# A change to a kernel

A Trainium2 kernel in raw Bass. Each change is traced through the code before it is run; then its result is given, and at the end why.

## The inputs

From the reference program:

~~~python
D_MODEL = 1024
BATCH = 1
SEQ = 512
DEPTH = 2
N_MIXERS = 2
EPS = 1e-6
SSM_EXPAND = 2
SSM_D_INNER = SSM_EXPAND * D_MODEL
SSM_HEAD_DIM = 64
SSM_HEADS = SSM_D_INNER // SSM_HEAD_DIM
SSM_GROUPS = 8
SSM_HEADS_PER_GROUP = SSM_HEADS // SSM_GROUPS
SSM_STATE = 128
SSM_CONV = 4
SSM_CHUNK = 128
SSM_BC_DIM = SSM_GROUPS * SSM_STATE
SSM_CONV_DIM = SSM_D_INNER + 2 * SSM_BC_DIM
SSM_IN_DIM = SSM_D_INNER + SSM_CONV_DIM + SSM_HEADS
ATT_HEAD_DIM = 64
ATT_Q_HEADS = D_MODEL // ATT_HEAD_DIM
ATT_KV_HEADS = 4
ATT_GQA = ATT_Q_HEADS // ATT_KV_HEADS
ATT_WIDTH = ATT_Q_HEADS * ATT_HEAD_DIM
ATT_KV_WIDTH = ATT_KV_HEADS * ATT_HEAD_DIM
ATT_IN_DIM = 2 * ATT_WIDTH + 2 * ATT_KV_WIDTH
WINDOW = 128
ATT_BLOCK = 128
ROPE_THETA = 500000.0
ROPE_DIM = ATT_HEAD_DIM // 4
N_SSM_LAYERS = (DEPTH + 1) // 2
N_ATT_LAYERS = DEPTH // 2
CHUNK = 64
D_CONV = D_MODEL // 2
N_CONV_GROUPS = 4
CONV_WIDTH = 31
D_POOL = D_MODEL // 2
POOL_WINDOWS = (2, 4, 8, 16)
HG_HEADS = 8
HG_DV = HG_DK
def setup_inputs(seed=0):
    out = dict(first_inputs(seed))
    for name, value in second_inputs(seed + 1).items():
        if name != "x":
            out[name + "_2"] = value
    return out
def setup_inputs(seed=0):
    import zlib
    import numpy as np
    out = dict(_drawn_inputs(seed))
    spreads = {}
    factors = {'att_sinks': 6.453,
     'cp_dw_b_2': 8.0,
     'cp_ln_g_2': 3.464,
     'cp_ln_b_2': 8.0,
     'cp_pool_scale_2': 2.769,
     'hg_gn_g_2': 3.843}
    for name, (base, spread) in spreads.items():
        noise = np.random.default_rng([zlib.crc32(name.encode()), seed]).standard_normal(out[name].shape)
        drawn = base * np.exp(spread * noise) if base else spread * noise
        out[name] = __import__('jax').numpy.asarray(drawn.astype(out[name].dtype))
    for name, factor in factors.items():
        out[name] = (out[name] * factor).astype(out[name].dtype)
    return out
~~~

## The kernel

This version passes the check below. Parts that the changes do not touch are left out, as marked.

~~~python
from contextlib import ExitStack
import concourse.bass as bass
import numpy as np
from concourse import mybir
ALU = mybir.AluOpType
ACT = mybir.ActivationFunctionType
AX = mybir.AxisListType
F32 = mybir.dt.float32
F32R = mybir.dt.float32r
I32 = mybir.dt.int32
U32 = mybir.dt.uint32
P = 128
# ... lines 13 to 15 left out
NCH = L // P
# ... lines 17 to 21 left out
HD = 64
SB0, SC0, SDT0 = 2 * SI, 2 * SI + 1024, 2 * SI + 2048
TAPS = 4
KVH = 4
CW = 31
# ... lines 27 to 32 left out
HP = P // 2
# ... lines 34 to 36 left out
LEAD = {"ssm": 2, "att": 2, "cp": 2, "up0": 1, "hg": 1, "up1": 1}
HALVES = 4
HALF = KT * UC // 2
NEG = -1.0e30
MAGIC = 1.5 * 2.0 ** 23
N_PAR = 19
# ... lines 43 to 50 stand in the diff
def shape_constants():
    i = np.arange(P)
    c = np.zeros((P, C_N), np.float32)
    c[:, C_ID:C_ID + P] = np.eye(P)
# ... lines 55 to 64 stand in the diff
    inv = np.float32(500000.0) ** (-np.arange(0, 16, 2, dtype=np.float32) / np.float32(16))
    c[:, C_INV] = [inv[d % 64 % 8] if d % 64 < 16 else 0.0 for d in i]
    m = np.zeros((P, len(LEVELS) * HP + P), np.float32)
    for n, w in enumerate(LEVELS):
# ... lines 69 to 74 left out
PI_BELOW = 3.1415925
# ... lines 76 to 81 left out
class Unit:
    def __init__(self, w, pieces, k0, kt, tiles, first, last):
        self.w, self.pieces, self.k0, self.kt = w, pieces, k0, kt
        self.tiles, self.first, self.last = tiles, first, last
        self.cols = max(c + n for c, _, n in pieces)
def plan(w):
    units, phases = [], {}
    state = {"tile": 0}
    def add(name, weight, columns, shares):
        u0, t0 = len(units), state["tile"]
        n = sum(x[2] for x in columns) // P
        tiles = list(range(t0, t0 + n))
        for j, (k0, kt) in enumerate(shares):
            units.append(Unit(weight, columns, k0, kt, tiles, j == 0, j == len(shares) - 1))
        state["tile"] += n
        lo, hi, a, b = phases.get(name, (u0, None, t0, None))
# ... lines 98 to 115 left out
    for h in range(KVH):
        add("att", w["att_in"], [(0, h * UC, UC)], whole)
        add("att", w["att_in"], [(0, D + h * HD, HD), (HD, D + 256 + h * HD, HD)], whole)
        add("att", w["att_in"], [(0, D + 512 + h * UC, UC)], whole)
# ... lines 120 to 133 left out
def build(nc, x, positions, pre_norm, post_norm, ssm_w_in, ssm_conv_w, ssm_conv_b, ssm_dt_bias,
# ... lines 135 to 143 left out
    for u in units:
        for t in u.tiles:
# ... lines 146 to 148 left out
    def tiles_of(name):
        return range(phases[name][2], phases[name][3])
# ... lines 151 to 164 left out
    for name, count in (("pre0", KT), ("y", 16), ("pre1", KT), ("att", KT), ("pre2", KT), ("cp", KT),
# ... lines 166 to 170 left out
    with ExitStack() as ctx:
        def sb(name, shape, dt=F32):
            return ctx.enter_context(nc.sbuf_tensor(name, shape, dt))
        def sem(name):
            return ctx.enter_context(nc.semaphore(name))
        cst = sb("cst", [P, C_N])
# ... lines 177 to 205 left out
        ident = cst[:, C_ID:C_ID + P]
# ... lines 207 to 216 left out
        xdt = R.take("m_xdt", [P, NCH, HPG * HD])
        xde = R.take("m_xde", [P, NCH - 1, HPG * HD])
        Bt = R.take("m_Bt", [P, NCH - 1, P])
        cbm = R.take("m_cbm", [P, NCH, P])
        G = R.take("m_G", [P, HPG, L])
        EC = R.take("m_EC", [P, HPG, L])
        Hs = R.take("m_Hs", [P, NCH - 1, HPG * HD])
# ... lines 224 to 239 left out
        cosT = R.take("a_cos", [P, L])
        sinT = R.take("a_sin", [P, L])
        qraw = R.take("a_qraw", [P, 2, L])
        kvraw = R.take("a_kvraw", [P, L])
        qr = R.take("a_qr", [P, 2, 2, L])
        kd = R.take("a_kd", [P, 2, 2, L])
        vt = R.take("a_vt", [P, 2, NCH, HD])
        rtmp = R.take("a_rtmp", [P, 2, L])
# ... lines 248 to 284 left out
        SM = R.take("h_sm", [P, 2, L])
# ... lines 286 to 293 left out
        mp = [ctx.enter_context(nc.psum_tensor(f"mp{i}", [P, L], F32)) for i in range(4)]
# ... lines 295 to 317 left out
        bc_ready, e_ready, seg_ready, dec_ready, gc_ready = (sem(s) for s in (
            "bc_ready", "e_ready", "seg_ready", "dec_ready", "gc_ready"))
        st_ready, h_ready, y_ready, y_read, yg_ready, gsq_ready = (sem(s) for s in (
# ... lines 321 to 328 stand in the diff
        shifts_landed = [sem(f"shifts_landed{t}") for t in range(4)]
        poolw_landed, conv_ready, mean_ready, centred, lsq_ready, var_ready = (sem(s) for s in (
            "poolw_landed", "conv_ready", "mean_ready", "centred", "lsq_ready", "var_ready"))
# ... lines 332 to 349 left out
        def tile_taken(eng, t):
            eng.wait_ge(bank_read[t % 4], t // 4 + 1)
        def out_tile(name, k):
            return phases[name][2] + k
        in_names = ["ssm", "att", "cp", "up0", "hg", "up1"]
# ... lines 355 to 357 left out
        def x_wait(eng, v, k):
            if v <= 2:
                eng.wait_ge(x_tile, KT * v + k + 1)
            else:
                tile_taken(eng, out_tile(out_names[v - 1], k))
        norm_cols = (P_PRE, P_PRE + KT, P_MIX, P_FFN, P_MIX + KT, P_FFN + KT, P_FINAL)
        block = ctx.enter_context(nc.Block())
        def load_norms(eng):
            def rows(r0, n, src):
                eng.dma_start(prow[r0:r0 + n, 2, :], src).then_inc(norm_landed, 16)
            rows(0, 16, pre_norm.rearrange("l (t p) -> (l t) p", p=P))
            rows(16, 16, post_norm.rearrange("l (t p) -> (l t) p", p=P))
            rows(32, 32, ssm_conv_b.rearrange("l (t p) -> (l t) p", p=P))
            rows(64, 16, ssm_gate_norm.rearrange("l (t p) -> (l t) p", p=P))
            rows(80, 16, norm_mix.rearrange("l (t p) -> (l t) p", p=P))
            rows(96, 16, norm_ffn.rearrange("l (t p) -> (l t) p", p=P))
            rows(112, 8, final_g.rearrange("(t p) -> t p", p=P))
            rows(120, 8, hg_gn_g.rearrange("l (t p) -> (l t) p", p=P))
        def load_parameters(eng):
            def load(dst, src):
                eng.dma_start(dst, src).then_inc(par_landed, 16)
            def rows(s, r0, n, src):
                load(prow[r0:r0 + n, s, :], src)
            load(cst[:, C_ID + P:], shape_const[:, C_ID + P:])
            rows(0, 0, P, ssm_conv_w.rearrange("o k (t p) -> (o k t) p", p=P))
# ... lines 383 to 387 left out
            rows(3, 0, 4, cp_dw_b.rearrange("l (t p) -> (l t) p", p=P))
            rows(3, 4, 4, cp_ln_g.rearrange("l (t p) -> (l t) p", p=P))
            rows(3, 8, 4, cp_ln_b.rearrange("l (t p) -> (l t) p", p=P))
            rows(3, 12, 4, cp_pool_scale.rearrange("l (t p) -> (l t) p", p=P))
            rows(3, 16, 16, hg_lb_logits.rearrange("l (t p) -> (l t) p", p=P))
# ... lines 393 to 396 left out
        def _(sp):
            def load_x(i):
                cols = slice(i * 2 * P, (i + 1) * 2 * P)
# ... lines 400 to 402 left out
            for q, (u, i) in enumerate(halves):
# ... lines 404 to 415 left out
                dst = stage[:, s, 0:(kb - ka) * un.cols].rearrange("p (k n) -> p k n", k=kb - ka)
                for c, n0, w in un.pieces:
                    src = un.w[(un.k0 + ka) * P:(un.k0 + kb) * P, n0:n0 + w].rearrange("(k p) n -> p k n", p=P)
                    sp.dma_start(dst[:, :, c:c + w], src).then_inc(landed[s], 16)
# ... lines 420 to 433 left out
        def _(pool):
            count = [0] * HALVES
            for q, (u, i) in enumerate(halves):
                un, s = units[u], q % HALVES
                ka, kb = rows_of(u, i)
                part = slice(0, (kb - ka) * un.cols)
# ... lines 440 to 459 left out
                for v, name in ((1, "att"), (2, "cp")):
# ... lines 461 to 464 left out
        def _(pe):
# ... lines 466 to 477 left out
            def granules(name, hi, lo, split, lead=0, after_first=None, ahead=None):
                u0, u1, t0, _ = phases[name]
                for k in range(KT if lead else 0):
# ... lines 481 to 483 left out
                    for u in range(u0, u0 + lead):
# ... lines 485 to 487 left out
                        for m, t in enumerate(units[u].tiles):
                            if k == 0 and t >= 4:
                                pe.wait_ge(bank_read[t % 4], t // 4)
                            cols = slice(m * P, (m + 1) * P)
# ... lines 492 to 495 left out
                            if k == KT // 2 - 1 and t == units[u].tiles[-1]:
# ... lines 497 to 499 left out
                            if k == KT - lead and t == t0 and after_first:
# ... lines 501 to 503 left out
                for u in range(u0 + lead, u1):
                    un = units[u]
                    for m, t in enumerate(un.tiles):
# ... lines 507 to 511 left out
                        for k in range(un.kt):
# ... lines 513 to 517 left out
                            if t == t0:
                                pe.wait_ge(split_done, split(kk) + 1)
                            cols = slice(m * P, (m + 1) * P)
# ... lines 521 to 526 left out
                            if k == un.kt // 2 - 1 and m == len(un.tiles) - 1:
# ... lines 528 to 533 left out
            def run(gran, n=None):
                if n is None:
                    for _ in gran:
                        pass
                else:
                    for _ in range(n):
                        next(gran, None)
# ... lines 541 to 553 left out
            def turn_rows(slots):
                for s in slots:
                    rows = 48 if s == 3 else P
                    mm = pe.transpose(mp[0][:, s * P:s * P + rows], prow[0:rows, s, :], ident[0:rows, 0:rows])
# ... lines 558 to 564 left out
            def mamba():
                gran = h_granules("ssm", "pre0", LEAD["ssm"], lambda: sum_squares(pre_round[0]),
                                  lambda k: turn_x(k + 3))
                run(gran, 6)
# ... lines 569 to 572 left out
                def turn_dt():
                    pe.wait_ge(dt_v, DT_V)
                    for i, src in enumerate((acs, dtmp[6], dtmp[8])):
                        for c in range(NCH):
                            mm = pe.transpose(mp[2][:, (i * NCH + c) * SH:(i * NCH + c + 1) * SH],
                                              src[:, c * P:(c + 1) * P], ident[0:SH, 0:SH])
                    mm.then_inc(dt_turned, 1)
                def turn_and_cb(g):
# ... lines 581 to 595 left out
                    for c in range(NCH):
                        s = slice(c * P, (c + 1) * P)
# ... lines 598 to 608 left out
                def states(g):
# ... lines 610 to 612 left out
                    for c in range(NCH - 1):
                        dst = mp[2][:, c * 256:(c + 1) * 256] if c < 2 else mp[3][:, 0:256]
                        mm = pe.matmul(dst, Bt[:, c, :], xde[:, c, :], start=True, stop=True)
                    mm.then_inc(st_ready, 1)
                def y_tile(g, t):
# ... lines 618 to 621 left out
                    for c in range(NCH):
                        s = slice(c * P, (c + 1) * P)
                        for j in range(2):
                            h = 2 * t + j
                            mm = pe.matmul(mp[t][j * HD:(j + 1) * HD, s], xdt[:, c, h * HD:(h + 1) * HD], G[:, h, s],
                                           start=True, stop=(c == 0))
                        for j in range(2 if c else 0):
                            h = 2 * t + j
                            mm = pe.matmul(mp[t][j * HD:(j + 1) * HD, s], Hs[:, c - 1, h * HD:(h + 1) * HD],
# ... lines 631 to 634 left out
                for g in range(SG + 1):
                    def mix(slot):
# ... lines 637 to 643 left out
                        elif slot == 1:
                            spread(p, 0)
                            spread(p, 1)
                        elif slot == 2:
# ... lines 648 to 650 left out
                        elif slot == 4:
                            y_tile(p, 0)
                        elif slot == 5:
                            y_tile(p, 1)
                    for slot in range(6):
                        if g < SG and (g or slot > 1):
                            run(gran, 2)
                        mix(slot)
                        if g == SG:
                            run(gran_out, (2, 4, 4, 4, 4, 4)[slot])
                pe.wait_ge(gate_sq, 1)
                pe.matmul(mp[3][:, :], ones[:, :], sqsum[:, :], start=True, stop=True).then_inc(gate_sum, 1)
                run(gran_out)
                pe.wait_ge(gate_rstd, 1)
# ... lines 665 to 682 stand in the diff
                        mm = pe.transpose(mp[2][:, c * P:(c + 1) * P], kvraw[:, c * P:(c + 1) * P], ident)
                    mm.then_inc(v_turned, 1)
                def scores(h, i):
                    t, n = i // 4, i % 4
                    pe.wait_ge(qk_ready, h + 1)
                    if i >= 2:
                        pe.wait_ge(s_read, 8 * h + i - 1)
                    for j in range(2):
                        k0 = max(n - 1, 0) * P
                        w = (n + 1) * P - k0
                        mm = pe.matmul(mp[i % 2][:, (j + 1) * UC - w:(j + 1) * UC],
                                       qr[:, h % 2, t, n * P:(n + 1) * P], kd[:, h % 2, j, k0:k0 + w],
                                       start=True, stop=True)
                    mm.then_inc(s_ready, 1)
                def turn_p(h, i):
# ... lines 698 to 701 left out
                        for half in range(2):
                            if i % 4 or half:
                                mm = pe.transpose(mp[2][:, (2 * j + half) * P:(2 * j + half + 1) * P],
                                                  pp[:, i % 2, j, half * P:(half + 1) * P], ident)
# ... lines 706 to 711 stand in the diff
                    for j in range(2):
                        for half in range(0 if n else 1, 2):
                            mm = pe.matmul(mp[3][j * HD:(j + 1) * HD, n * P:(n + 1) * P],
                                           vt[:, h % 2, n - 1 + half, :], pT[:, i % 2, j, half, :],
                                           start=(half == 0 or n == 0), stop=(half == 1))
                    mm.then_inc(pv_done, 1)
                gran_out = granules("att_out", lambda k: oh[:, k, :], lambda k: ol[:, k, :],
                                    lambda k: split0["att"] + k)
# ... lines 720 to 726 stand in the diff
                            if 0 <= k - 2 < 8:
                                turn_p(h - 1, k - 2)
                            if 0 <= k - 3 < 8:
# ... lines 730 to 739 stand in the diff
                gran = h_granules("cp", "pre2", LEAD["cp"], lambda: sum_squares(pre_round[2]))
                def convolve(t):
                    pe.wait_ge(taps_ready, t + 1)
                    pe.wait_ge(shifts_landed[t], 16 * SHIFTS * SHIFTS)
                    if t >= 2:
                        pe.wait_ge(conv_ready, t - 1)
                    for m in range(8):
                        for b in range(SHIFTS):
                            mm = pe.matmul(mp[t % 2][b * CB:(b + 1) * CB, :], taps[:, m, t, b, :],
# ... lines 749 to 757 stand in the diff
                pe.wait_ge(poolw_landed, 16)
                for g in range(4):
                    pe.wait_ge(window_ready, g + 1)
# ... lines 761 to 771 left out
                gran = granules("cp_out", lambda k: ch[:, k, :], lambda k: cl[:, k, :],
                                lambda k: split0["cp"] + (k + 4) % KT)
                run(gran, 3)
# ... lines 775 to 778 left out
                run(gran)
            def ffn(i, v, turn=None):
                run(h_granules(f"up{i}", f"pre{v}", LEAD[f"up{i}"], lambda: sum_squares(pre_round[v])))
                gran = granules(f"down{i}", lambda k: gh[:, k, :], lambda k: gl[:, k, :],
                                lambda k: split0[f"up{i}"] + k)
                if turn:
                    for k in range(0, KT, 2):
                        run(gran, 16 if k == 0 else 12 if k < KT - 2 else None)
                        turn(k)
                        turn(k + 1)
                run(gran)
            def hgrn():
                gran = h_granules("hg", "pre4", LEAD["hg"], lambda: sum_squares(pre_round[4]))
                def level(n, s):
# ... lines 793 to 798 left out
                    else:
                        pe.wait_ge(hb_ready, n + 1)
                        tile_taken(pe, tiles_of("hg")[0] + 8 * (n // 2) + j)
                    x = XL[:, (7 * n + s - 1) % 3, :]
                    w = LEVELS[s - 1] if s else 0
                    for c in range(NCH):
# ... lines 805 to 808 left out
                        for half in range(2):
                            rows = slice(half * HP, (half + 1) * HP)
                            at = c * P + half * HP
                            if s == 0:
                                mm = pe.matmul(mp[m % 2][rows, at:at + HP], hk[:, b, j, at:at + HP],
                                               hq[:, b, j, at:at + HP], start=True, stop=True)
                            else:
# ... lines 816 to 818 left out
                                mm = pe.matmul(mp[m % 2][rows, to:to + HP // 2], left, right, start=True, stop=True)
# ... lines 820 to 828 left out
                def states(n):
# ... lines 830 to 833 left out
                    for c in range(NCH - 1):
                        cs = slice(c * P, (c + 1) * P)
                        mm = pe.matmul(mp[2][:, cs], Kt[:, c, :], hvt[:, b, j, cs], start=True, stop=True)
                    mm.then_inc(hst_ready, 1)
                def turn_v(p, j):
                    tile_taken(pe, tiles_of("hg")[0] + 8 * p + 4 + j)
                    if j:
                        pe.wait_ge(vt_ready, 2 * p + 1)
                    elif p:
                        pe.wait_ge(hs_ready, 2 * p)
                    for c in range(NCH):
                        mm = pe.transpose(mp[2][:, c * P:(c + 1) * P], hvt[:, p % 2, j, c * P:(c + 1) * P], ident)
                    mm.then_inc(vt_turned, 1)
                def output(n):
# ... lines 848 to 853 left out
                    for c in range(NCH):
                        cs = slice(c * P, (c + 1) * P)
# ... lines 856 to 866 left out
                for p in range(HH // 2 + 1):
                    for k in range(16):
                        n, s = 2 * (p - 1) + k // 8, k % 8
                        run(gran if p < HH // 2 else gran_out, 1)
                        if p:
# ... lines 872 to 874 left out
                            elif s == 2:
                                turn_k(n)
                            elif s == 3 and n:
                                head_sum(n - 1)
                            elif s == 5:
                                states(n)
                        if p < HH // 2 and k >= 14:
                            turn_v(p, k - 14)
                output(HH - 1)
                head_sum(HH - 1)
                run(gran_out)
# ... lines 886 to 903 left out
        def _(act):
            steps = [0]
            def step(ins):
                ins.then_inc(act_step, 1)
                steps[0] += 1
                return steps[0]
            def after(n=None):
                act.wait_ge(act_step, steps[0] if n is None else n)
            def high(n, dst):
                act.wait_ge(value_ready, n + 1)
                act.activation(dst, val[:, n % 2, :], ACT.Copy).then_inc(hi_ready, 1)
            def square(r, k, src):
                if k:
# ... lines 917 to 919 left out
                    dst = sq[:, k % 2, :]
                else:
                    if r:
                        act.wait_ge(sum_ready, r)
                    dst = sqsum[:, :]
                act.activation(dst, src[:, k, :], ACT.Square).then_inc(sq_ready, 1)
            def load_ln():
                act.preload_act_table_set("natural_log")
            def inverse_root(bank, n, dst):
                step(act.activation(root[:, :], bank[:, :], ACT.Ln, bias=eps_col[:, 0:1], scale=1.0 / n))
                after()
                return act.activation(dst, root[:, :], ACT.Exp, scale=-0.5)
# ... lines 932 to 935 left out
            def post_norm_of(i, yo):
                for k in range(KT):
                    tile_taken(act, out_tile(out_names[i], k))
# ... lines 939 to 960 left out
            act.dma_start(ident, shape_const[:, C_ID:C_ID + P]).then_inc(const_landed, 16)
# ... lines 962 to 966 left out
            def mamba():
# ... lines 968 to 970 left out
                tile_taken(act, 0)
# ... lines 972 to 980 left out
                def last_tap(g, j):
# ... lines 982 to 984 left out
                    tile_taken(act, t)
# ... lines 986 to 994 left out
                def silu_z(g, j):
                    tile_taken(act, ssm0 + 6 * g + 4 + j)
# ... lines 997 to 1006 left out
                def fall_within(g, h):
                    if h == 0 and g == 0:
                        act.wait_ge(tok_ready, 1)
                    for c in range(NCH):
                        s = slice(c * P, (c + 1) * P)
                        f = tokT[:, 0, c, HPG * g + h:HPG * g + h + 1]
                        ins = act.activation(G[:, h, s], mp[h % 2][:, s], ACT.Relu, bias=f, scale=-1.0)
                    ins.then_inc(seg_ready, 1)
# ... lines 1015 to 1066 left out
            def attention():
# ... lines 1068 to 1070 left out
                    tile_taken(act, tiles_of("att")[0] + 5 * h + 3 + j)
# ... lines 1072 to 1092 left out
                act.activation(cosT[:, :], cosT[:, :], ACT.Sin).then_inc(sin_done, 1)
# ... lines 1094 to 1106 left out
            def conv_pool():
                act.dma_start(poolw[:, :, :], cp_pool_w[0].rearrange("g c d -> c g d")).then_inc(poolw_landed, 16)
                t0 = tiles_of("cp")[0]
# ... lines 1110 to 1155 left out
            def ffn(i, v):
                t0, n0 = tiles_of(f"up{i}")[0], split0[f"up{i}"]
# ... lines 1158 to 1163 left out
            def hgrn():
# ... lines 1165 to 1167 left out
                t0 = tiles_of("hg")[0]
# ... lines 1169 to 1277 left out
        def _(dve):
            steps = [0]
            def step(ins):
                ins.then_inc(dve_step, 1)
                steps[0] += 1
                return steps[0]
            def after(n=None):
                dve.wait_ge(dve_step, steps[0] if n is None else n)
# ... lines 1286 to 1332 left out
            dve.tensor_copy(prow[32:48, 3, :].rearrange("t (j d) -> t j d", j=2),
                            skip_raw[:, :].unsqueeze(2).to_broadcast([16, 2, HD])).then_inc(skip_ready, 1)
            dve.wait_ge(rstd_ready, pre_round[0] + 1)
            def mamba():
# ... lines 1337 to 1341 left out
                def take(g, j):
                    t, n = ssm0 + 6 * g + j, 4 * g + j
                    tile_whole(dve, t)
                    if j >= 4:
                        if g:
                            dve.wait_ge(yg_ready, 2 * g - 5 + j)
                        dst = sz[:, j - 4, :]
                    else:
                        if n >= 2:
                            dve.wait_ge(conv_done, n - 1)
                        dst = raw[:, n % 2, TAPS - 1:]
                    dve.tensor_tensor(dst, gp[t % 4][:, :], rstd[:, :], ALU.mult).then_inc(bank_read[t % 4], 1)
# ... lines 1354 to 1379 left out
                step(dve.tensor_tensor_scan(acs[:, :], cst[0:SH, C_RESET:C_RESET + L], a[:, :], 0.0,
# ... lines 1381 to 1393 left out
                def conv(g, j):
# ... lines 1395 to 1397 left out
                    for i in range(TAPS - 2, -1, -1):
                        col = P_CONVW + i * 32 + conv_tile(g, j)
                        ins = dve.scalar_tensor_tensor(v, raw[:, n % 2, i:i + L], prm[:, col:col + 1], v,
                                                       ALU.mult, ALU.add)
                        if i:
                            step(ins)
                            after()
                        else:
                            ins.then_inc(conv_done, 1)
                def scale_x(g, t):
# ... lines 1408 to 1410 left out
                    src = mp[t][:, :].rearrange("p (c h d) -> p c h d", c=NCH, h=2)
                    for dst, i, n in ((xdt, 1, NCH), (xde, 2, NCH - 1)):
                        o = dst[:, :, t * P:(t + 1) * P].rearrange("p c (h d) -> p c h d", h=2)
                        f = tokT[:, i, 0:n, HPG * g + 2 * t:HPG * g + 2 * t + 2].unsqueeze(3).to_broadcast([P, n, 2, HD])
                        ins = dve.tensor_tensor(o, src[:, 0:n], f, ALU.mult)
                        if i == 1:
                            step(ins)
                    ins.then_inc(xt_read, 1)
                def mask_cb(g):
                    dve.wait_ge(cb_ready, g + 1)
                    m = cst[:, C_CAUSAL:C_CAUSAL + P].unsqueeze(1).to_broadcast([P, NCH, P])
# ... lines 1422 to 1432 left out
                def recur(g):
                    dve.wait_ge(st_ready, g + 1)
                    step(dve.tensor_copy(Hs[:, 0, :], mp[2][:, 0:256]))
                    for c in (1, 2):
                        after()
                        f = cd[:, :, c].unsqueeze(2).to_broadcast([P, HPG, HD])
# ... lines 1439 to 1441 left out
                        ins = dve.tensor_tensor(Hs[:, c, :], Hs[:, c, :],
                                                mp[2][:, 256:512] if c == 1 else mp[3][:, 0:256], ALU.add)
                        if c == 1:
                            step(ins)
                    ins.then_inc(h_ready, 1)
                def gate_y(g, t):
# ... lines 1448 to 1462 left out
                    ins = dve.tensor_tensor(sqsum[:, :], sqsum[:, :], sq[:, t, :], ALU.add)
                    if n < 15:
                        step(ins)
                        after()
                    else:
                        ins.then_inc(gate_sq, 1)
# ... lines 1469 to 1472 left out
                for g in range(SG + 1):
                    p = g - 1
                    for slot in range(6):
                        if g < SG and slot < 4 and (g or slot > 1):
                            take(g, slot)
                        if g > 0:
# ... lines 1479 to 1482 left out
                            elif slot == 1:
# ... lines 1484 to 1487 left out
                            elif slot == 2:
# ... lines 1489 to 1493 left out
                            elif slot == 4:
                                gate_y(p, 0)
                            elif slot == 5:
# ... lines 1497 to 1520 left out
            def attention():
                parts = two_pi_parts()
                posf, t0, t1 = trig[0], trig[1], trig[2]
                for b in range(2):
                    step(dve.memset(kd[HD:, b, 0, :], 0.0))
                    step(dve.memset(kd[0:HD, b, 1, :], 0.0))
                def tables():
# ... lines 1528 to 1530 left out
                    step(dve.tensor_scalar(posf[:, :], posf[:, :], cst[:, C_INV:C_INV + 1], None, ALU.mult))
                    after()
                    for dst, shift in ((sinT, 0.0), (cosT, 0.25)):
                        step(dve.tensor_scalar(t0[:, :], posf[:, :], 0.15915494309189535, shift, ALU.mult, ALU.add))
                        after()
                        step(dve.tensor_scalar(t0[:, :], t0[:, :], MAGIC, None, ALU.add))
                        after()
                        step(dve.tensor_scalar(t0[:, :], t0[:, :], -MAGIC, None, ALU.add))
                        after()
                        src = posf
                        for c in parts:
                            step(dve.scalar_tensor_tensor(t1[:, :], t0[:, :], -c, src[:, :], ALU.mult, ALU.add))
                            after()
                            src = t1
                        if shift:
                            step(dve.tensor_scalar(t1[:, :], t1[:, :], float(np.pi / 2), None, ALU.add))
                            after()
                        ins = dve.tensor_scalar(dst[:, :], t1[:, :], PI_BELOW, -PI_BELOW, ALU.min, ALU.max)
                        if shift:
# ... lines 1550 to 1555 stand in the diff
                        dve.wait_ge(pt_turned, 8 * h + i - 1)
                    b, k0 = i % 2, (0 if i % 4 else P)
                    v = pp[:, b, :, k0:]
                    src = mp[i % 2][:, :].rearrange("p (j k) -> p j k", j=2)[:, :, k0:]
                    band = cst[:, C_BAND + k0:C_BAND + UC].unsqueeze(1).to_broadcast([P, 2, UC - k0])
                    dve.tensor_tensor(v, src, band, ALU.add).then_inc(s_read, 1)
                    dve.wait_ge(s_read, 8 * h + i + 1)
# ... lines 1563 to 1579 left out
                def gate_o(h, t):
                    n = split0["att"] + 2 * h + t
                    dve.wait_ge(pv_done, 8 * h + 4 * t + 4)
                    dve.wait_ge(silu_ready, 2 * h + t + 1)
                    dve.tensor_tensor(value_slot(n), mp[3][:, :], sgate[:, h % 2, t, :],
                                      ALU.mult).then_inc(value_ready, 1)
                def take(h, j):
# ... lines 1587 to 1624 stand in the diff
                            if 1 <= k <= 8:
                                normalise(h - 1, k - 1)
                            if k < 8:
                                mask_scores(h - 1, k)
                            if k == 6:
                                gate_o(h - 1, 0)
                            if k in (7, 11):
                                n = 2 * (h - 1) + (k == 11)
                                low(split0["att"] + n, oh[:, n, :], ol[:, n, :])
                        if h < KVH and k % 2 and k < 10:
# ... lines 1635 to 1644 stand in the diff
                    dve.tensor_copy(yo_a[:, k, :], gp[t % 4][:, :]).then_inc(bank_read[t % 4], 1)
                    if k:
                        add_square(dve, post_round[1], k - 1)
                add_square(dve, post_round[1], KT - 1)
# ... lines 1649 to 1673 left out
            def conv_pool():
                t0 = tiles_of("cp")[0]
# ... lines 1676 to 1690 left out
                def take(i):
                    half, j = i // 4, i % 2
                    if i >= 8:
                        dst = ub[:, i - 8, 16:]
                    elif i % 4 < 2:
                        dst = sig[:, j, :]
                    else:
                        dst = apad[:, 2 * half + j, CW - 1:CW - 1 + L]
                    tile_whole(dve, t0 + i)
                    dve.tensor_tensor(dst, gp[(t0 + i) % 4][:, :], rstd[:, :], ALU.mult).then_inc(bank_read[(t0 + i) % 4], 1)
                def gate(half):
                    for j in range(2):
                        tile_taken(dve, t0 + 4 * half + 2 + j)
# ... lines 1704 to 1707 left out
                def window(g):
                    tile_taken(dve, t0 + 8 + g)
                    src, w = ub[:, g, :], 1
                    while w < POOLW[g]:
                        dst = ws[:, 0 if w in (1, 4) else 1, :]
                        step(dve.tensor_tensor(dst[:, 2 * w - 1:], src[:, 2 * w - 1:], src[:, w - 1:16 + L - w], ALU.add))
                        after()
                        src, w = dst, 2 * w
                    d = window_out(g)
                    step(dve.tensor_scalar(d, src[:, 16:], 1.0 / w, None, ALU.mult))
                    after()
                    step(dve.tensor_tensor(d[:, 0:16], src[:, 16:32], cst[:, C_RC + 16 * g:C_RC + 16 * g + 16], ALU.mult))
# ... lines 1720 to 1750 left out
            def ffn(i, v):
                t0, n0 = tiles_of(f"up{i}")[0], split0[f"up{i}"]
                for n in range(FT // 2):
                    for j in range(2):
                        t = t0 + 4 * n + j
                        tile_whole(dve, t)
                        dve.tensor_tensor(sq[:, j, :], gp[t % 4][:, :], rstd[:, :], ALU.mult).then_inc(bank_read[t % 4], 1)
                    for j in range(2):
                        t = t0 + 4 * n + 2 + j
# ... lines 1760 to 1762 left out
                    for j in range(2):
                        tile_taken(dve, t0 + 4 * n + 2 + j)
                        dve.wait_ge(silu_ready, 2 * KVH + FT * (v // 5) + 2 * n + j + 1)
# ... lines 1766 to 1770 left out
            def hgrn():
                t0 = tiles_of("hg")[0]
# ... lines 1773 to 1788 left out
                def take(p, j):
                    t, b = t0 + 8 * p + j, p % 2
                    tile_whole(dve, t)
                    if j < 6:
                        if p >= 2:
                            dve.wait_ge(ho_ready, 2 * (p - 1))
                        dst = (hq, hb, hvt)[j // 2][:, b, j % 2, :]
                    else:
                        dst = hg[:, (2 * p + j - 6) % 3, :]
                    dve.tensor_tensor(dst, gp[t % 4][:, :], rstd[:, :], ALU.mult).then_inc(bank_read[t % 4], 1)
# ... lines 1799 to 1804 left out
                def scan(p, j):
                    dve.wait_ge(ln_f, 2 * p + j + 1)
                    b = hb[:, p % 2, j, :]
                    dve.tensor_tensor_scan(b, cst[:, C_RESET:C_RESET + L], b, 0.0, ALU.mult, ALU.add).then_inc(hb_ready, 1)
# ... lines 1809 to 1823 left out
                def level_products(m):
# ... lines 1825 to 1829 left out
                    tile_taken(dve, t0 + 8 * (n // 2) + j)
# ... lines 1831 to 1833 left out
                def collect(m):
                    n, s = m // 8, m % 8
                    dve.wait_ge(lv_ready, m + 1)
                    if s == 0:
# ... lines 1838 to 1842 left out
                        dst = SM[:, n % 2, :].rearrange("p (c t) -> p c t", c=NCH)
                        src = mp[m % 2][:, :].rearrange("p (c t) -> p c t", c=NCH)
                    else:
# ... lines 1846 to 1849 left out
                        dst = SM[:, n % 2, :].rearrange("p (c n k w) -> p c n k w", c=NCH, k=2, w=w)[:, :, :, 1, :]
                        src = mp[m % 2][:, 0:NCH * HP].rearrange("p (c n w) -> p c n w", c=NCH, w=w)
                    dve.copy_predicated(dst, lm.bitcast(U32), src).then_inc(lv_read, 1)
# ... lines 1853 to 1886 left out
                for p in range(HH // 2 + 1):
                    for k in range(16):
                        n, s = 2 * (p - 1) + k // 8, k % 8
                        if p:
# ... lines 1891 to 1895 left out
                            elif s == 1:
# ... lines 1897 to 1954 left out
~~~

## The check

Each version is built for the chip and then run in the instruction-level simulator with its race detector on. The run must end, and the outputs must be finite and agree with the reference within bounds. A version can fail by a data race, a semaphore race, a deadlock, NaN or inf, wrong values, a read of memory that it has not written, or a refusal by the build. The simulator fills memory that was never written with NaN and refuses most reads of bytes that still belong to an earlier tile.

## Change 1, to the kernel above

~~~diff
--- before.py
+++ after.py
@@ -43,8 +43,9 @@
 N_NORM = 8
 EARLY = 2
 DT_V = 3
-C_ID, C_CAUSAL, C_BAND, C_ROT, C_RESET, C_RC, C_INV = 0, 128, 256, 512, 640, 1152, 1216
-C_N = 1217
+C_ID, C_CAUSAL, C_BAND, C_RESET, C_RC, C_INV, C_SIGN = 0, 128, 256, 512, 1024, 1088, 1089
+C_N = 1090
+PARTNER = [d + 8 if d < 8 else d - 8 if d < 16 else d for d in range(32)]
 P_CONVW, P_DW = 0, 128
 P_PRE, P_POST, P_CONVB, P_GATE, P_MIX, P_FFN, P_FINAL, P_GN = 256, 272, 288, 320, 336, 352, 368, 376
 P_DWB, P_LNG, P_LNB, P_PSC, P_LB, P_SKIP = 384, 388, 392, 396, 400, 416
@@ -55,10 +56,7 @@
     c[:, C_CAUSAL:C_CAUSAL + P] = i[:, None] <= i[None, :]
     c[:, C_BAND:C_BAND + P] = np.where(i[None, :] > i[:, None], 0.0, NEG)
     c[:, C_BAND + P:C_BAND + 2 * P] = np.where(i[None, :] <= i[:, None], 0.0, NEG)
-    for base in (0, 64):
-        for d in range(8):
-            c[base + d + 8, C_ROT + base + d] = -1.0
-            c[base + d, C_ROT + base + d + 8] = 1.0
+    c[:, C_SIGN] = [-1.0 if d % 64 < 8 else 1.0 for d in i]
     c[:, C_RESET:C_RESET + L] = np.arange(L)[None, :] % P != 0
     for g, w in enumerate(POOLW):
         c[:, C_RC + 16 * g:C_RC + 16 * g + 16] = 1.0 / np.minimum(np.arange(16) + 1, w)
@@ -321,8 +319,7 @@
             "st_ready", "h_ready", "y_ready", "y_read", "yg_ready", "gsq_ready"))
         gate_sq, gate_sum, gate_rstd = (sem(s) for s in ("gate_sq", "gate_sum", "gate_rstd"))
         posi_landed, trig_ready, sin_done = sem("posi_landed"), sem("trig_ready"), sem("sin_done")
-        rot_read = sem("rot_read")
-        rot_ready, v_turned, qk_ready = sem("rot_ready"), sem("v_turned"), sem("qk_ready")
+        v_turned, v_copied, qk_ready = sem("v_turned"), sem("v_copied"), sem("qk_ready")
         s_ready, s_read, m_ready, p_ready, pn_ready, pt_turned, pt_copied, pv_done = (sem(s) for s in (
             "s_ready", "s_read", "m_ready", "p_ready", "pn_ready", "pt_turned", "pt_copied", "pv_done"))
         taps_ready, gated_ready, conv_whole = sem("taps_ready"), sem("gated_ready"), sem("conv_whole")
@@ -665,18 +662,8 @@
                 sum_squares(post_round[0])
             def attention():
                 gran = h_granules("att", "pre1", LEAD["att"], lambda: sum_squares(pre_round[1]))
-                def rotate(h, tiles):
-                    for j in tiles:
-                        tile_taken(pe, tiles_of("att")[0] + 5 * h + j)
-                        if j < 2 and h:
-                            pe.wait_ge(s_read, 8 * h)
-                        elif j == 2:
-                            pe.wait_ge(rot_read, h + 1)
-                        src = qraw[:, j, :] if j < 2 else kvraw[:, :]
-                        pe.matmul(mp[j % 2][:, :], cst[:, C_ROT:C_ROT + P], src, start=True,
-                                  stop=True).then_inc(rot_ready, 1)
-                    if 2 not in tiles:
-                        return
+                def turn_v(h):
+                    tile_taken(pe, tiles_of("att")[0] + 5 * h + 2)
                     if h:
                         pe.wait_ge(pt_copied, 8 * h)
                     for c in range(NCH):
@@ -706,6 +693,7 @@
                     mm.then_inc(pt_turned, 1)
                 def pv(h, i):
                     t, n = i // 4, i % 4
+                    pe.wait_ge(v_copied, h + 1)
                     pe.wait_ge(pt_copied, 8 * h + i + 1)
                     if i in (0, 4) and 2 * h + i // 4:
                         pe.wait_ge(value_ready, split0["att"] + 2 * h + i // 4)
@@ -720,7 +708,7 @@
                 for h in range(KVH + 1):
                     for k in range(11):
                         if h < KVH:
-                            run(gran, (2, 1, 1, 1, 1, 1, 1, 1, 0, 1, 0)[k])
+                            run(gran, (1, 2, 1, 1, 1, 1, 1, 1, 0, 1, 0)[k])
                         else:
                             run(gran_out, (2, 1, 1, 1, 1, 2, 2, 2, 2, 2, 0)[k])
                         if h:
@@ -730,10 +718,8 @@
                                 pv(h - 1, k - 3)
                             if k < 8:
                                 scores(h - 1, k)
-                        if h < KVH and k == 9:
-                            rotate(h, (0, 1))
                     if h < KVH:
-                        rotate(h, (2,))
+                        turn_v(h)
                 run(gran_out)
                 sum_squares(post_round[1])
             def conv_pool():
@@ -749,9 +735,9 @@
                                            shifted[t % 3][:, b, m * SHIFTS:m * SHIFTS + L],
                                            start=(m == 0), stop=(m == 7))
                     mm.then_inc(conv_whole, 1)
-                run(gran, 16)
+                run(gran, 19)
                 convolve(0)
-                run(gran, 4)
+                run(gran, 3)
                 convolve(1)
                 run(gran)
                 convolve(2)
@@ -1550,6 +1536,8 @@
                             ins.then_inc(trig_ready, 1)
                         else:
                             step(ins)
+                            after()
+                            step(dve.tensor_scalar(dst[:, :], dst[:, :], cst[:, C_SIGN:C_SIGN + 1], None, ALU.mult))
                 def mask_scores(h, i):
                     dve.wait_ge(s_ready, 8 * h + i + 1)
                     if i >= 2 or h:
@@ -1587,38 +1575,36 @@
                     t = tiles_of("att")[0] + 5 * h + j
                     tile_whole(dve, t)
                     if h:
-                        dve.wait_ge(qk_ready, h)
+                        dve.wait_ge(v_copied, h)
                     dst = qraw[:, j, :] if j < 2 else kvraw[:, :] if j == 2 else sgate[:, h % 2, j - 3, :]
                     dve.tensor_tensor(dst, gp[t % 4][:, :], rstd[:, :], ALU.mult).then_inc(bank_read[t % 4], 1)
-                def rope(h, tiles):
-                    t0 = tiles_of("att")[0] + 5 * h
-                    for j in tiles:
-                        dve.wait_ge(rot_ready, 3 * h + j + 1)
-                        tile_taken(dve, t0 + j)
-                        rows = slice(0, P if j < 2 else HD)
-                        src = qraw[rows, j, :] if j < 2 else kvraw[rows, :]
-                        dst = qr[rows, h % 2, j, :] if j < 2 else kd[rows, h % 2, 0, :]
-                        if j or h:
-                            after()
-                        ins = dve.tensor_tensor(rtmp[rows, 0, :], mp[j % 2][rows, :], sinT[rows, :], ALU.mult)
-                        if j == 0:
-                            ins.then_inc(rot_read, 1)
-                        else:
-                            step(ins)
-                        step(dve.tensor_tensor(rtmp[rows, 1, :], src, cosT[rows, :], ALU.mult))
-                        after()
+                def rope(h, j):
+                    rows = slice(0, P if j < 2 else HD)
+                    src = qraw[rows, j, :] if j < 2 else kvraw[rows, :]
+                    dst = qr[rows, h % 2, j, :] if j < 2 else kd[rows, h % 2, 0, :]
+                    tile_taken(dve, tiles_of("att")[0] + 5 * h + j)
+                    if h:
+                        dve.wait_ge(s_ready, 8 * (h - 1))
+                    after()
+                    step(dve.stream_shuffle(rtmp[rows, 0, :], src, PARTNER))
+                    step(dve.tensor_tensor(rtmp[rows, 1, :], src, cosT[rows, :], ALU.mult))
+                    after(steps[0] - 1)
+                    step(dve.tensor_tensor(rtmp[rows, 0, :], rtmp[rows, 0, :], sinT[rows, :], ALU.mult))
+                    after()
+                    if j < 2:
                         step(dve.tensor_tensor(dst, rtmp[rows, 0, :], rtmp[rows, 1, :], ALU.add))
-                    if 2 not in tiles:
                         return
+                    step(dve.tensor_tensor(dst, rtmp[rows, 0, :], rtmp[rows, 1, :], ALU.add))
                     after()
-                    step(dve.tensor_copy(kd[HD:, h % 2, 1, :], kd[0:HD, h % 2, 0, :]))
+                    dve.tensor_copy(kd[HD:, h % 2, 1, :], kd[0:HD, h % 2, 0, :]).then_inc(qk_ready, 1)
+                def copy_v(h):
                     dve.wait_ge(v_turned, h + 1)
                     dve.tensor_copy(vt[:, h % 2, :, :], mp[2][:, :].rearrange("p (c d) -> p c d", c=NCH)[:, :, HD:]
-                                    ).then_inc(qk_ready, 1)
+                                    ).then_inc(v_copied, 1)
                 for h in range(KVH + 1):
                     for k in range(12):
                         if h < KVH and k == 11:
-                            rope(h, (2,))
+                            copy_v(h)
                         if h:
                             if k == 11:
                                 gate_o(h - 1, 1)
@@ -1635,10 +1621,12 @@
                             take(h, k // 2)
                             if h == 0 and k == 5:
                                 tables()
-                        if h < KVH and k == 10:
-                            if h == 0:
-                                dve.wait_ge(sin_done, 1)
-                            rope(h, (0, 1))
+                        if h == 0 and k == 10:
+                            dve.wait_ge(sin_done, 1)
+                            for j in (2, 0, 1):
+                                rope(h, j)
+                        if 0 < h < KVH and k in (4, 6, 8):
+                            rope(h, k // 2 - 2)
                 for k in range(KT):
                     t = out_tile("att_out", k)
                     tile_whole(dve, t)
~~~

### Trace

1. The hunks, in order.
 - Constants: `C_ROT` goes. `C_RESET, C_RC, C_INV` become 512, 1024, 1088, `C_SIGN` is 1089, `C_N` is 1090, and `PARTNER` is new.
 - `shape_constants`: the rotation matrix is replaced by a sign column.
 - Semaphores: `rot_read`, `rot_ready` are removed and `v_copied` is new.
 - PE: `rotate` (banks mp[0], mp[1]) is gone, and `turn_v(h)` (mp[2]) remains.
 - `pv` also waits on `v_copied`.
 - Granule counts move from (2,1,...) to (1,2,...), and `rotate` calls are dropped.
 - cp: `run(gran, 16)`/`4` become 19/3.
 - DVE `tables`: sinT's argument is multiplied by `C_SIGN`.
 - DVE `take` waits on `v_copied`. `rope(h, j)` uses `stream_shuffle`, and `qk_ready` is incremented by the kd copy. `copy_v` is separate.
 - The DVE loop has rope for h=0 at k=10 in order (2,0,1), and for later heads at k=4,6,8.

2. Constant layout. RESET is 512 wide, 512..1023. RC takes 4*16=64, 1024..1087. INV is 1088 and SIGN 1089, so `C_N` 1090 fits. `load(cst[:, C_ID + P:], ...)` carries the new column with `C_INV`, which the same routine reads earlier. Closed.

3. Does the shuffle give the same rotation? The old matrix gave out[d] = -x[d+8] for d<8 and out[d+8] = x[d]. `PARTNER` maps 0..7 to 8..15 and back, and the sign is -1 for d%64<8. Partitions 32..47 are also swapped, but their `C_INV` is 0, so sinT is sin(0)=0 and the product vanishes. The permutation stays within 32 partitions. Closed.

4. The sign is applied before the sine. Sine is odd, so sin(-a) = -sin(a). In `tables` the clamp is stepped, `after()` waits, then the multiply is stepped. The cosT pass holds several later `after()` calls before the instruction that increments `trig_ready`, so ACT sees the signed argument. Closed.

5. With `rotate` gone, its waits go: `tile_taken`, `s_read >= 8h`, `rot_read`. Who protects mp[0], mp[1] for `scores(h, 0)` and `scores(h, 1)`, which have no `s_read` wait of their own? For h=1, mp[1] was last read by `mask_scores(0, 7)` at DVE k=7 of iteration 1, which itself waits `s_read` >= 8. `rope(1, 2)` follows at k=8 and raises `qk_ready` to 2, and `scores(1, 0)` waits for 2. The same holds for h=2 and 3. Closed.

6. Who protects mp[2] between `copy_v(h)` and `turn_p(h, 0)`, now that `qk_ready` excludes the v copy? The waits of `turn_p` are left out. `pv` takes `v_copied >= h+1`, but `turn_p(h,0)` at k=2 precedes it. On DVE, `copy_v(h)` precedes `mask_scores(h,0)`, which waits for its own `s_read`, and then `normalise(h,0)`. The Trainium skill states that the VectorE queue is strict FIFO, so the copy precedes the probabilities that `turn_p` transposes. No failure shown.

7. vt: `copy_v(h)` overwrites the slot of head h-2. `gate_o(h-2, 1)`, at k=11 of iteration h-1, waited for all eight `pv_done` of that head. kvraw: `take(h, 2)` waits `v_copied >= h`, which implies that `turn_v(h-1)` finished. Closed.

8. Later heads' rope: takes 0, 1, 2 run at k=1, 3, 5 and ropes at k=4, 6, 8. `qr[:, h % 2]` was last read by scores of head h-2, and `s_ready >= 8(h-1)` covers those. rtmp reuse is covered by the leading `after()`. The two products write different planes. `after(steps[0] - 1)` covers the shuffle, and the full `after()` covers both products. For these heads j runs 0,1,2, so the increment comes last.

9. Granules: can `scores(0, 0)` block PE before tile 4 is whole, while DVE sits in `take(0, 4)`? At two granules per tile, 20 tiles need 40, and the loop runs 4*10=40. mamba's 6+8+7*12=98 and hg's 64 fit the same rate. Iteration 0 therefore issues 10 granules, five tiles, and `take(0, 4)` is served. In iteration 1 the running counts at k=1,3,5,7,9 are 3,5,7,9,10, against needs of 2,4,6,8,10. Closed. For cp, 19 granules reach into tile 9, which needs tile 5 taken. The DVE loop there is left out, so nothing is charged.

10. Head 0's rope. The code is `for j in (2, 0, 1): rope(h, j)`. `rope(0, 2)` writes kd slot 0 and ends with `tensor_copy(kd[HD:, ...]).then_inc(qk_ready, 1)`, so `qk_ready` is 1 there. Only afterwards does `rope(0, 0)` write `qr[:, 0, 0, :]`, through a shuffle, two multiplies and an add, and then `rope(0, 1)` writes `qr[:, 0, 1, :]`. Does the reader wait for anything later?

11. The reader is PE in iteration h=1, k=0: `scores(0, 0)`. It waits `qk_ready >= 0+1`; the `s_read` wait starts at i=2. Its matmul reads `qr[:, 0, 0, 0:128]`. Earlier on PE, `turn_v(0)` waits for tile 2's bank read, and the one granule of tile 5 needs tile 1's bank read. Both come from takes at k<=5 of iteration 0, before any rope. `scores(0, 1)` likewise reads `qr[:, 0, 0, 128:256]` with nothing more.

12. Could `v_copied` help? On PE it is waited only in `pv`, first at k=3. `scores(0, 2)` waits `s_read >= 1`, from `mask_scores(0, 0)`, queued on DVE after all three ropes, so i>=2 is ordered. Only i=0 and i=1 are open. Their wait can be met while DVE is four instructions short of the qr plane. PE has finished its head-0 granules and is typically already parked on `qk_ready`, so the overlap is likely as well as permitted. In the old order `qk_ready` came from the v copy, after every rope.

13. Weighing: the rotation algebra, PSUM reuse and slot reuse hold where lines are printed. Head 0's `qk_ready` is raised before DVE writes the query plane that PE reads on that signal. The write of `qr[:, 0, 0, :]` and the read in `scores(0, 0)` and `scores(0, 1)` are unordered in every schedule. Stale or NaN data would follow from this same fault. The forecast is that the race detector reports a data race on qr between DVE and PE.

Verdict before the run: it fails with a data race (chance of passing: 4 in 100).

### Result

The version read memory that it had not written, or went out of bounds.

~~~text
RuntimeError: Attempt to read data for sbuf tensor a_qr_89 (id: 62) accessed memory that's potentially conflicting with
  - m_yo_80 (line 200, 
~~~

## Trying a fix

Steps 10 to 12 found it: a_qr_89 is the `qr` that `scores(0, 0)` reads, and the conflicting m_yo_80 is the earlier owner of bytes not yet rewritten. The message is cut after line 200. Head 0 must raise `qk_ready` last; later heads already do.

~~~diff
--- before.py
+++ after.py
@@ -1624,5 +1624,5 @@
                         if h == 0 and k == 10:
                             dve.wait_ge(sin_done, 1)
-                            for j in (2, 0, 1):
+                            for j in range(3):
                                 rope(h, j)
                         if 0 < h < KVH and k in (4, 6, 8):
~~~

Head 0 now writes both query planes before `rope(0, 2)`, whose leading `after()` waits for their steps, so `qk_ready` at 1 covers `qr` and both `kd` planes. No count or semaphore total changes, and PE needs nothing between the three ropes. The remaining risk is a second fault hidden by this early stop, such as the cp count of 19 granules or the `turn_p` waits on mp[2], both resting on left-out lines. Chance of passing: 88 in 100.

The patched version passed the check.

The run confirms that head 0's order was the fault that stopped the check; the patched version was not run on a chip. The patch cures it: `rope(0, 2)` comes last, as for the later heads, and no wait is added. Nothing of the change is given up, and no other printed place needs mending. The pass met none of the second faults that the forecast feared in left-out lines, but no run tested the 19 granules or the mp[2] hand-over alone.

## Why change 1 failed

The deciding rule is the one that the check states: it refuses most reads of bytes that still belong to an earlier tile. Before the change, `qk_ready` was raised by the `vt` copy, queued after every rope. A chip could be harmed too (not run): the Trainium skill's big-picture page says that engines run in parallel and synchronize only through semaphores, and here the signal precedes the data.

The trace in hindsight. Steps 10 to 12 found the true fault, and their counts hold: only i = 0 and i = 1 are open, and the add that writes the first query plane is the fourth instruction after the increment.

Step 13 went wrong in naming the report. It forecast that the race detector would report a data race on `qr`, and it set aside stale or NaN data as a mere consequence. It did not ask which part of the check would speak first.

The printed code pointed elsewhere. `scores(0, 0)` can want head 0's plane before its very first write, so no older `qr` data exists there. The message names `m_yo` as the owner of bytes of `a_qr`, which shows that attention buffers reuse mamba bytes. Step 12 had itself noted that PE is typically already parked on `qk_ready`, which puts the read ahead of the write.

To carry over. When an increment moves onto one call of a loop, check in every order in which the loop is run that it is ordered after each write on which its reader relies, unless another wait of the reader covers that write. If the early reader, ordered after the earlier owner's writes, would precede the buffer's first write in reused space, expect the ownership check, which refuses most such reads, to speak before the race detector.
